# A change to a kernel

A Trainium2 kernel in Tile. Each change is traced through the code before it is run; then its result is given, and at the end why.

## The inputs

From the reference program:

~~~python
D_MODEL = 1024
BATCH = 1
SEQ = 256
DEPTH = 2
GRID_W = 64
CTX_LEN = 256
N_HEADS_A = 4
DH_A = 64
DV_A = 2 * DH_A
WIDTH_A = N_HEADS_A * DV_A
N_HEADS_B = 4
DK_B = 64
DV_B = 64
WIDTH_BK = N_HEADS_B * DK_B
WIDTH_B = N_HEADS_B * DV_B
FN_GROUPS = 4
FN_GROUP_DIM = 64
WIDTH_C = FN_GROUPS * FN_GROUP_DIM
MIX_WIDTH = WIDTH_A + WIDTH_B + WIDTH_C
PROJ_SIZES = (WIDTH_A, WIDTH_A, WIDTH_A, WIDTH_BK, WIDTH_BK, WIDTH_BK, WIDTH_B, WIDTH_B, WIDTH_C)
PROJ_WIDTH = 3 * WIDTH_A + 3 * WIDTH_BK + 2 * WIDTH_B + WIDTH_C
D_FF = 2816
CONV_W = 3
Q_BLOCK = 128
CHUNK = 64
ROPE_BASE = 10000.0
EPS = 1e-6
HEAD_DIM = 64
NORM_EPS = 1e-6
RWKV_HEADS = 8
RWKV_WIDTH = RWKV_HEADS * HEAD_DIM
RWKV_DECAY_RANK = 64
RWKV_ICLR_RANK = 64
RWKV_GATE_RANK = 128
RWKV_GN_EPS = 64e-5
NSA_Q_HEADS = 8
NSA_KV_GROUPS = 2
NSA_CMP_LEN = 32
NSA_CMP_STRIDE = 16
NSA_CMP_HIDDEN = 256
NSA_SEL_BLOCK = 64
NSA_SEL_TOPN = 16
NSA_WINDOW = 512
NSA_FORCE_SCORE = 1e9
SWA_Q_HEADS = 8
SWA_KV_HEADS = 2
def setup_inputs(seed=0):
    out = dict(first_inputs(seed))
    for name, value in second_inputs(seed + 1).items():
        if name != "x":
            out[name + "_2"] = value
    return out
def setup_inputs(seed=0):
    import zlib
    import numpy as np
    out = dict(_drawn_inputs(seed))
    spreads = {}
    factors = {'lam_qk': 3.013,
     'hgrn_norm_w': 3.938,
     'conv_b': 3.164,
     'ln2_w_2': 3.165,
     'lnf_w_2': 2.843,
     'rwkv_k_k_2': 4.699,
     'rwkv_ln_w_2': 4.182,
     'rwkv_ln_b_2': 3.779,
     'nsa_pe_k_2': 6.508,
     'swa_sinks_2': 5.327}
    for name, (base, spread) in spreads.items():
        noise = np.random.default_rng([zlib.crc32(name.encode()), seed]).standard_normal(out[name].shape)
        drawn = base * np.exp(spread * noise) if base else spread * noise
        out[name] = __import__('jax').numpy.asarray(drawn.astype(out[name].dtype))
    for name, factor in factors.items():
        out[name] = (out[name] * factor).astype(out[name].dtype)
    return out
~~~

## The kernel

This version passes the check below. Parts that the changes do not touch are left out, as marked.

~~~python
import math
from contextlib import ExitStack
import numpy as np
import concourse.bass as bass
import concourse.tile as tile
from concourse import mybir
from concourse.masks import make_identity
F32 = mybir.dt.float32
F32R = mybir.dt.float32r
BF16 = mybir.dt.bfloat16
F16 = mybir.dt.float16
I32 = mybir.dt.int32
U32 = mybir.dt.uint32
U8 = mybir.dt.uint8
F8 = mybir.dt.float8e4
AF = mybir.ActivationFunctionType
OP = mybir.AluOpType
AX = mybir.AxisListType
PSUM = bass.MemoryType.PSUM
D = 1024
KD = 8
S = 256
FF = 2816
NJ = 22
EPS = 1e-6
LEVELS = [64, 32, 16, 8, 4, 2, 1]
RLEV = [1, 2, 4, 8, 16, 32]
IN2 = 51
J_GROUPS = [(0, 8), (8, 8), (16, 6)]
def _consts():
# ... lines 31 to 40 left out
        same = (u // (2 * m)) == (t // (2 * m))
# ... lines 42 to 50 left out
    cs = np.concatenate([np.cos(a), np.sin(a)], axis=1)
# ... lines 52 to 57 left out
    pos_c = np.tile(np.arange(64), 4).astype(f)
# ... lines 59 to 98 left out
def _cols(v):
    return v.reshape(-1, 128).T
def _units(w, g=128):
    k, c = w.shape
    return w.reshape(k // 128, 128, c // g, g).transpose(2, 1, 0, 3).reshape(c // g, 128, (k // 128) * g)
_PP = {}
# ... lines 105 to 123 left out
def _pack(inp):
    pp = _pp_layout()
    P = np.empty((128, pp["n"]), np.float32)
    def put(key, arr):
        o, w = pp[key]
        P[:, o:o + w] = arr
    g = {k: np.asarray(v) for k, v in inp.items()}
    perm = np.concatenate([np.r_[j * 128:(j + 1) * 128, FF + j * 128:FF + (j + 1) * 128] for j in range(NJ)])
    for li in range(2):
# ... lines 133 to 136 left out
        put(("hgn", li), _cols(np.tile(g["hgrn_norm_w"][li], 2)))
# ... lines 138 to 197 left out
    def __init__(self, alloc, n, w, dt=F32):
        self.per, self.w = 1024 // w, w
        self.tiles = [alloc(dt)[:, :min(self.per, n - i) * w].rearrange("p (a b) -> p a b", b=w) for i in range(0, n, self.per)]
    def __getitem__(self, k):
        return self.tiles[k // self.per][:, k % self.per, :]
def weave(*streams):
    run = [[t0, i, g] for i, (t0, g) in enumerate(streams)]
    while run:
        r = min(run, key=lambda x: x[:2])
        try:
            r[0] += next(r[2])
        except StopIteration:
            run.remove(r)
class K:
    def __init__(self, ctx, tc, A):
# ... lines 213 to 215 left out
        self.cst = ctx.enter_context(tc.tile_pool(name="cst", bufs=1))
        self.ws = ctx.enter_context(tc.tile_pool(name="ws", bufs=2))
        self.dram = ctx.enter_context(tc.tile_pool(name="dram", bufs=1, space=bass.MemoryType.DRAM))
        self.ident = self.cst.tile([128, 128], F32, name="ident")
        make_identity(nc, self.ident)
        self.ones = self.cst.tile([128, 128], F32, name="ones")
        nc.vector.memset(self.ones, 1.0)
        self.pp = self.cst.tile([128, _pp_layout()["n"]], F32, name="pp")
        nc.sync.dma_start(self.pp, A["pp"])
        self.bo = self.cst.tile([128, 128], F32, name="bo")
        nc.sync.dma_start(self.bo, A["c_b"][:, 0:128])
        self.rs = ctx.enter_context(tc.tile_pool(name="rs", bufs=1, reuse_waits="tile"))
        self.eps = {}
        for v in (EPS, 1.0, 64e-5):
            t = self.cst.tile([128, 1], F32, name=f"b{len(self.eps)}")
            nc.vector.memset(t, v)
            self.eps[v] = t
    def arena(self, stack, name, **tags):
        self.ar = stack.enter_context(self.tc.tile_pool(name=name, bufs=1, reuse_waits="tile"))
        self.tags = tags
    def t(self, tag, n=None, dt=F32):
        c, bufs = self.tags[tag]
        return self.ar.tile([128, c], dt, tag=tag, bufs=bufs, name=tag)[:, :n or c]
    def a4(self, dt=F32):
        return self.t("a4", None, dt)
    def a2(self, dt=F32):
        return self.t("a2", None, dt)
    def a1(self, dt=F32):
        return self.t("a1", None, dt)
    def tn(self, n=64):
        return self.t("tn", n)
    def par(self, *key):
        o, w = _PP[key if len(key) > 1 else key[0]]
        return self.pp[:, o:o + w]
    def psum(self, stack, name, **banks):
        self.ps = stack.enter_context(self.tc.tile_pool(name=name, bufs=1, space=PSUM, reuse_waits="tile"))
        self.banks = banks
    def bank(self, tag):
        return self.ps.tile([128, 512], F32, tag=tag, bufs=self.banks[tag], name=tag)
    def mm(self):
        return self.bank("mm")
    def ax(self):
        return self.bank("ax")
    def cs(self, o, i):
        self.nc.scalar.activation(o, i, AF.Copy)
    def cv(self, o, i):
        self.nc.vector.tensor_copy(o, i)
    def raw(self, src, n, tag="raw", bufs=4):
        t = self.ws.tile([128, 1024], F32, tag=tag, bufs=bufs, name="raw")
        self.nc.sync.dma_start(t[:, :n], src)
        return t
    def unit(self, src, n=1024, eng=None):
        r = self.raw(src, n)
        h = self.ws.tile([128, 1024], F32R, tag="wh", bufs=3, name="wh")
        l = self.ws.tile([128, 1024], F32R, tag="wl", bufs=3, name="wl")
        with ExitStack() as behind:
            if self.behind:
                for ins in self.behind.pop(0):
                    behind.enter_context(self.tc.issue_after(ins))
            self.split(r[:, :n], h[:, :n], l[:, :n], eng)
        return h, l
    def split(self, x, h, l, eng=None):
        return (self.nc.scalar.activation(h, x, AF.Copy).ins,
                (eng or self.nc.vector).tensor_tensor(l, x, h.bitcast(F32), op=OP.subtract).ins)
    def mm3(self, ps, lh, ll, rh, rl, first, last):
        t = self.nc.tensor
        t.matmul(ps, lh, rh, start=first, stop=False)
        t.matmul(ps, lh, rl, start=False, stop=False)
        return t.matmul(ps, ll, rh, start=False, stop=last).ins
    def proj_f(self, u, H, L, t0, T, n=KD, c0=0):
        h, l = u
        p = self.mm()
        for k in range(n):
            c = slice(c0 + k * 128, c0 + (k + 1) * 128)
            self.mm3(p[:, :T], h[:, c], l[:, c], H[k][:, t0:t0 + T], L[k][:, t0:t0 + T], k == 0, k == n - 1)
        return p
    def rstd(self, X, t0, T):
        nc = self.nc
        p = self.ax()
        for k in range(KD):
            sq = self.a2()[:, :T]
            nc.scalar.activation(sq, X[k][:, t0:t0 + T], AF.Square)
            nc.tensor.matmul(p[:, :T], self.ones, sq, start=k == 0, stop=k == KD - 1)
        r = self.a2()[:, :T]
        nc.scalar.activation(r, p[:, :T], AF.Sqrt, bias=self.eps[EPS], scale=1.0 / D)
        nc.vector.reciprocal(r, r)
        return r
    def rsq(self, p, T):
        r = self.a2()[:, :T] if T == 512 else self.rs.tile([128, 256], F32, tag="r", bufs=2, name="r")
        self.nc.scalar.activation(r, p, AF.Sqrt, bias=self.eps[EPS], scale=1.0 / D)
        self.nc.vector.reciprocal(r, r)
        return r
    def rsqrt(self, out, x, alloc, scale, bias):
        V, n = self.nc.vector, x.shape[1]
        v, y, t = out, alloc(n), alloc(n)
        V.tensor_scalar(v, x, scale, bias, op0=OP.mult, op1=OP.add)
        V.tensor_scalar(t.bitcast(U32), v.bitcast(U32), 1, None, op0=OP.logical_shift_right)
        V.tensor_scalar(y.bitcast(U32), t.bitcast(U32), -1.0, float(0x5f3759df), op0=OP.mult, op1=OP.add)
        V.tensor_scalar(v, v, -0.5, None, op0=OP.mult)
        for i in range(3):
            V.tensor_tensor(t, y, y, op=OP.mult)
            V.tensor_tensor(t, t, v, op=OP.mult)
            V.scalar_tensor_tensor(out if i == 2 else y, t, 1.5, y, op0=OP.add, op1=OP.mult)
            yield 0.5
# ... lines 320 to 340 left out
    def norm_split(self, X, t0, T, streams, H, L, r=None):
# ... lines 342 to 365 left out
MT = 1.5
MN = "h3"
MORD = [0, 1, 6, 7, 4, 5, 2, 3]
class Squares:
    def __init__(self, kk, T):
        self.kk, self.T, self.n = kk, T, 0
    def add(self, x, scale=1.0):
        kk = self.kk
        sq = kk.a2()[:, :self.T]
        kk.nc.scalar.activation(sq, x, AF.Square, scale=scale)
# ... lines 376 to 384 left out
class Rows:
    def __init__(self, kk, pool):
        self.kk, self.rs = kk, pool
        self.x = [pool.tile([128, D], F32, name=f"row{tt}") for tt in range(2)]
    def col(self):
        return self.rs.tile([128, 1], F32, tag="ss", bufs=8, name="ss")
    def add(self, tt, ps, scale, w, xw):
        kk, nc = self.kk, self.kk.nc
        cs = [slice(hf * 512, hf * 512 + 512) for hf in range(2)]
# ... lines 394 to 406 left out
    def table(self, ins):
        t = self.col()
        with self.kk.tc.issue_after(ins):
            self.kk.nc.scalar.activation(t, self.kk.eps[1.0], AF.Sqrt)
    def parts(self):
        return [Big(lambda dt: self.rs.tile([128, 1024], dt, tag="hl", bufs=4, name="hl"), KD, 256, F32R) for _ in range(2)]
    def diag(self, r):
        d = self.rs.tile([128, 128], F32, tag="dg", bufs=2, name="dg")
        return d, self.kk.nc.vector.tensor_scalar(d, self.kk.ident, r, None, op0=OP.mult).ins
    def last(self, part, ps, scale, w, scratch):
        kk, nc = self.kk, self.kk.nc
        wr, *xw = scratch
        nc.sync.dma_start(wr, w.to_broadcast([128, D]))
        H, L = self.parts()
# ... lines 421 to 423 left out
        for tt in range(2):
            ts = slice(tt * 128, tt * 128 + 128)
            d, di = self.diag(self.add(tt, ps, scale, wr, xw[tt]))
            for half in range(2):
                p = kk.bank("tp") if tt else ps[0, half]
                for j in range(4):
                    k = half * 4 + j
                    nc.tensor.matmul(p[:, j * 128:j * 128 + 128], xw[tt][:, k * 128:k * 128 + 128], d, start=True, stop=True)
                pv = p.rearrange("p (a b) -> p a b", b=128)
                h, l = (x.tiles[half][:, :, ts] for x in (H, L))
                ins = nc.scalar.activation(h, pv, AF.Copy).ins
                lows.append((l, pv, h))
# ... lines 436 to 438 left out
        kk.behind = [(), (ins, low), (ins, low)]
        return H, L
    def final(self, part, ps, w, scratch, out):
        kk, nc = self.kk, self.kk.nc
# ... lines 443 to 456 left out
def first_block(kk, new_x, dbg):
    nc, tc, A = kk.nc, kk.tc, kk.A
    V, SC, PE, GP = nc.vector, nc.scalar, nc.tensor, nc.gpsimd
    ctx = ExitStack()
    cst = ctx.enter_context(tc.tile_pool(name="a_cst", bufs=1))
    banks = ExitStack()
    kk.psum(banks, "psA", mm=2, ax=3, s=2, tp=1)
    kk.arena(ctx, "arA", a4=(1024, 25), a2=(512, 6), a1=(256, 4), tn=(16, 6), ls=(8, 6), ST=(512, 2), sq=(256, 2), e=(512, 4),
             aT=(512, 2), aq=(128, 1), o=(512, 2))
    bo, ident = kk.bo, kk.ident
    cT = cst.tile([128, 16], F32, name="cT")
    SC.activation(cT, kk.par("c"), AF.Silu)
    mods = {}
    bias_d = None
    rp = cst.tile([128, 640], F32, name="rp")
    cos, sin, rot = rp[:, 0:256], rp[:, 256:512], rp[:, 512:640]
    cz = cst.tile([128, 8, 32], F32, name="cz")
    V.memset(cz, 0.0)
    kk.cv(cz[:, :, 0:2], cT.rearrange("p (k s) -> p k s", s=2))
    pick = ident.rearrange("p (j c) -> p j c", j=4)[:, :, 0:2]
    def ada_steps(li, sec):
        m = cst.tile([128, 8, 2], F32, name=f"mod{li}_{sec}")
# ... lines 479 to 485 left out
        r = cst.tile([128, 256], F32, tag="adr", bufs=2, name="adr")
# ... lines 487 to 493 left out
    def ada(li, sec):
        if (li, sec) not in mods:
            weave((0.0, ada_steps(li, sec)))
        return mods[li, sec]
    def scale1(li, sec, norm):
        m = ada(li, sec)
        a = cst.tile([128, 8, 2], F32, name=f"a{li}_{sec}")
        V.scalar_tensor_tensor(a, m, 1.0, kk.par(norm, li).unsqueeze(2).to_broadcast([128, 8, 2]),
                               op0=OP.add, op1=OP.mult)
        return a
    c_m = cst.tile([128, 15, 128], U8, name="c_m")
    xz = [cst.tile([128, 2, 2, 64], F32, name=f"xz{i}") for i in range(3)]
    for t in xz:
        GP.memset(t, 0.0)
    def half1(t, sgn=0.5):
        V.tensor_scalar(t, t, sgn, 0.5, op0=OP.mult, op1=OP.add)
    def load_x(src, t0, T, eng):
        x = Big(new_x if T == 256 else kk.a4, KD, T)
        for i, t in enumerate(x.tiles):
            eng.dma_start(t, src[:, i * x.per:(i + 1) * x.per, t0:t0 + T])
        return x
    def opening(x, H, L):
# ... lines 516 to 525 left out
        for j in range(4):
            PE.matmul(p[:, j * 128:j * 128 + 128], ident[:, j * 32:j * 32 + 1].to_broadcast([128, 128]), s, start=True, stop=True)
        r = kk.a2()
        kk.cs(r, p)
        for k in range(KD):
            (GP if k % 2 else V).tensor_tensor(x[k], x[k], r, op=OP.mult)
        a, sh = (cst.tile([128, 8, 2], F32, name=n) for n in ("a0_1", "mod0_0"))
        b1 = cst.tile([128, 8], F32, name="b1")
        V.tensor_scalar(b1, kk.par("b_ada", 0)[:, 8:16], 1.0, None, op0=OP.add)
        b0, n1 = kk.par("b_ada", 0)[:, 0:8], kk.par("norm1", 0)
        pick4 = cst.tile([128, 2], F32, name="pick4")
        V.tensor_reduce(pick4, ident.rearrange("p (j c) -> p c j", j=4)[:, 0:2, :], axis=AX.X, op=OP.add)
        pz = [kk.mm(), kk.mm(), kk.bank("s"), kk.bank("s")]
        pq = kk.ax()
        def modulated(j):
            pt = kk.bank("tp")
            for i in range(2):
# ... lines 543 to 547 left out
                r = cst.tile([128, 256], F32, tag="adr", bufs=2, name="adr")[:, :128]
# ... lines 549 to 552 left out
            for i in range(2):
                xs = x[j][:, i * 256:i * 256 + 256]
                V.tensor_scalar(xs, xs, a[:, j, i:i + 1], sh[:, j, i:i + 1], op0=OP.mult, op1=OP.add)
            kk.split(x[j], H[j], L[j], GP)
        us = {}
        def products(j):
            if j % 2 == 0:
                us["z"] = kk.unit(A["w_z"][j // 2])
            if j == 0:
                us["q"] = kk.unit(A["w_in"][0, 0])
            c = slice(j % 2 * 512, j % 2 * 512 + 512)
            for tt in range(4):
                ts = slice(tt * 128, tt * 128 + 128)
                kk.mm3(pz[tt], H[j][:, ts], L[j][:, ts], us["z"][0][:, c], us["z"][1][:, c], j == 0, j == KD - 1)
            c = slice(j * 128, j * 128 + 128)
            kk.mm3(pq, us["q"][0][:, c], us["q"][1][:, c], H[j], L[j], j == 0, j == KD - 1)
# ... lines 569 to 577 left out
    for li in range(2):
# ... lines 579 to 582 left out
        H = Big(kk.a4, KD, 512, F32R)
        L = Big(kk.a4, KD, 512, F32R)
# ... lines 585 to 599 left out
        def need(n):
            while n not in have:
                yield 1.0
        def tok_group(u, tts, dst, fn, d0=0):
            us = [kk.unit(A["w_int"][li, u, kh]) for kh in range(2)]
            for tt in tts:
                ts = slice(tt * 128, (tt + 1) * 128)
                p = kk.mm()
                for k in range(KD):
                    h, l = us[k // 4]
                    c = slice(k % 4 * 256, (k % 4 + 1) * 256)
                    kk.mm3(p[:, :256], H[k][:, ts], L[k][:, ts], h[:, c], l[:, c], k == 0, k == KD - 1)
                fn(dst(tt - d0), p[:, :256])
                yield 2.6
        def rope(dst, p, o, scale=1.0):
            r = kk.a1()
            SC.activation(r, p[:, o:o + 256], AF.Copy, scale=scale)
            p2 = kk.bank("tp")
            PE.matmul(p2[:, :256], rot, r, start=True, stop=True)
            t = kk.a1()
            V.tensor_tensor(t, p2[:, :256], sin, op=OP.mult)
            nc.gpsimd.tensor_tensor(r, r, cos, op=OP.mult)
            V.tensor_tensor(dst, r, t, op=OP.add)
# ... lines 623 to 627 left out
        Q = {}
# ... lines 629 to 670 left out
        def modulation(secs, t, name=None):
            if name:
                yield from need(name)
            for i, sec in secs:
                for _ in ada_steps(i, sec):
                    yield t
                have.add(f"mod{i}_{sec}")
        g = z
        kf = Big(kk.a4, 4, T)
        def recurrence():
# ... lines 681 to 694 left out
                def lsig(dst, src, sgn):
                    a = kk.a2()
                    SC.activation(a, src, AF.Abs)
                    SC.activation(a, a, AF.Exp, scale=-1.0)
                    SC.activation(a, a, AF.Ln, bias=kk.eps[1.0])
                    V.tensor_scalar(dst, src, sgn, 0.0, op0=OP.mult, op1=OP.min)
                    V.tensor_tensor(dst, dst, a, op=OP.subtract)
# ... lines 702 to 706 left out
            def softlog(a):
                with tc.issue_after(first.ins):
                    SC.activation(a, a, AF.Abs)
                    SC.activation(a, a, AF.Exp, scale=-1.0)
                    SC.activation(a, a, AF.Ln, bias=kk.eps[1.0])
# ... lines 712 to 725 left out
            for j in range(4):
                p = kk.ax()
                for tt in tts:
                    PE.transpose(p[:, tt * 128:(tt + 1) * 128], kt[tt][:, j * 128:j * 128 + 128], ident)
                kk.cv(kf[j], p[:, T0:512])
                yield 1.0
            yield from need("d1")
            dec = kk.tn(16)
            c_e = kk.a1()
            nc.sync.dma_start(c_e, A["c_r"][:, 2048:2304])
# ... lines 736 to 743 left out
            for n in range(4):
                for dr, order in ((0, [0, 1, 2, 3]), (1, [1, 0, 3, 2])):
# ... lines 746 to 759 left out
                    new = cst.tile([128, 2, 64], F32, tag=f"st{dr}{n}", name="st")
# ... lines 761 to 770 left out
            for fc in range(2):
                GP.tensor_tensor(kfs[fc], kf[fc], kf[2 + fc], op=OP.add)
            gs_ = []
            for i in range(2):
                h, l = kk.a4(F32R), kk.a4(F32R)
                x = g.tiles[i].rearrange("p a b -> p (a b)")
                kk.cs(h, x)
                GP.tensor_tensor(l, x, h.bitcast(F32), op=OP.subtract)
                gs_.append((h, l))
            if not last:
# ... lines 781 to 783 left out
            for n, (fc, tp, dr) in enumerate(blocks):
                E = Es[n] = []
                p = None
                for i in range(5):
                    if i:
                        SC.activation(E[q][:, :, half * 128:half * 128 + 128], p.rearrange("p (a b) -> p a b", b=128), AF.Exp)
                    if i < 4:
                        q, half = i // 2, i % 2
                        if not half:
                            if 2 * n + q > 2:
                                yield from need(f"L{2 * n + q - 3}")
                            E.append(kk.a4().rearrange("p (a b) -> p a b", b=256))
                        tt = tp * 2 + half
                        cc = slice(dr * 256 + fc * 128, dr * 256 + fc * 128 + 128)
                        w = c_r[dr][:, q * 512:q * 512 + 512]
# ... lines 799 to 805 left out
        def levels():
            yield from need("states")
            kfs = mixed["kfs"]
            for n, (fc, tp, dr) in enumerate(blocks):
                t0 = tp * 256 - T0
                tsl = slice(t0, t0 + 256)
                qf = qh[fc][:, tsl]
                if dr == 0:
                    sq_ = []
                    ps = [kk.ax(), kk.ax()]
                    for half in range(2):
                        hs = slice(t0 + half * 128, t0 + half * 128 + 128)
                        for e in range(2):
                            es = slice(e * 64, e * 64 + 64)
                            PE.matmul(ps[e][:, half * 128:half * 128 + 128], kfs[fc][es, hs], qh[fc][es, hs], start=True, stop=True)
                    yield 1.2
                    ST = kk.t("ST").rearrange("p (h e b) -> p h e b", h=2, e=2)
                    for e in range(2):
                        V.tensor_tensor(ST[:, :, e, :], ps[e][:, :256].rearrange("p (a b) -> p a b", b=128),
                                        ident[:].unsqueeze(1).to_broadcast([128, 2, 128]), op=OP.mult)
                yield from need(f"E{n}")
                E = Es.pop(n)
                s_ = kk.t("sq")
                GP.tensor_tensor(s_, E[1][:, 3, :], qf, op=OP.mult)
                sq_.append(s_)
                a, b = (0, 1) if dr == 0 else (1, 0)
                def scaled(l):
                    m = LEVELS[l]
                    ev = E[l // 4][:, l % 4, :].rearrange("p (n two m) -> p n two m", two=2, m=m)
                    kv = kf[dr * 2 + fc][:, tsl].rearrange("p (n two m) -> p n two m", two=2, m=m)
                    (GP if l % 2 else V).tensor_tensor(ev[:, :, a, :], ev[:, :, a, :], kv[:, :, a, :], op=OP.mult)
                    for e in range(2):
                        es = slice(e * 64, e * 64 + 64)
                        x4, q4 = (t[es].rearrange("p (h n two m) -> p h n two m", h=2, two=2, m=m)[:, :, :, b, :]
                                  for t in (E[l // 4][:, l % 4, :], qf))
                        V.tensor_tensor(xz[l % 3][es, :, e, :].rearrange("p h (n m) -> p h n m", m=m), x4, q4, op=OP.mult)
                scaled(0)
                for l, m in enumerate(LEVELS):
                    yield 0.6
                    p = kk.ax()
                    for half in range(2):
                        PE.matmul(p[:, half * 128:half * 128 + 128], E[l // 4][:, l % 4, half * 128:half * 128 + 128],
                                  xz[l % 3][:, half].rearrange("p e t -> p (e t)"), start=True, stop=True)
                    if l < 6:
                        scaled(l + 1)
                    yield 0.6
                    V.copy_predicated(ST.rearrange("p h e (n two m) -> p (h e) n two m", two=2, m=m)[:, :, :, b, :],
                                      c_m[:, dr * 7 + l, :].rearrange("p (n two m) -> p n two m", two=2, m=m)[:, :, b, :]
                                      .unsqueeze(1).to_broadcast([128, 4, 64 // m, m]),
                                      p[:, :256].rearrange("p (q n m) -> p q n m", q=4, m=m))
# ... lines 856 to 860 left out
                p = kk.ax()
                for half in range(2):
                    tt = tp * 2 + half
                    hs = slice(half * 128, half * 128 + 128)
                    es_ = [slice(0, 64), slice(64, 128)]
                    drs = [d for d in range(2) if st[d, tt] is not None]
                    for e in range(2):
                        h = fc * 2 + e
                        PE.matmul(p[es_[e], hs], ih[tt][:, h * 64:h * 64 + 64], ST[:, half, e, :], start=True, stop=not drs)
                    for d in drs:
                        for e in range(2):
                            PE.matmul(p[es_[e], hs], st[d, tt][es_[e], fc, :], sq_[d][es_[e], hs], start=False, stop=d == drs[-1])
                yield 1.2
                kk.cv(qf, p[:, :256])
                if n == len(blocks) - 1:
                    have.add("rec")
        def fourier():
            nonlocal bias_d
            yield from need("uf")
            four = mixed["four"] = uf.tiles[0].rearrange("p (s o) t -> p s o t", o=2)
            c_f = kk.a4()
            nc.sync.dma_start(c_f, A["c_dft"][:, 0:1024])
# ... lines 883 to 886 left out
            for s in ([1] if last else [0, 1]):
# ... lines 888 to 899 left out
                for ob in range(2):
                    p = kk.bank("s")
                    for fc in range(2):
                        PE.matmul(p[:, :256], wf[:, fc, ob * 128:ob * 128 + 128], y[:, fc, :], start=fc == 0, stop=fc == 1)
                    kk.cs(four[:, s - T0 // 256, ob, :], p[:, :256])
                yield 4.0
            have.add("four")
            if not last:
                bias_d = make_bias(kk)
        catH, catL = [None] * 8, [None] * 8
        def attention():
# ... lines 911 to 915 left out
            ls = kk.t("ls")
            V.tensor_reduce(ls[:, 0:2], lp, axis=AX.X, op=OP.add)
            SC.activation(ls[:, 0:2], ls[:, 0:2], AF.Exp)
            nlam = ls[:, 2:3]
# ... lines 920 to 926 left out
        def heads(*hds):
            yield from need("lam")
            nlam, subw = mixed["lam"]
            for hd in hds:
# ... lines 931 to 935 left out
                for s in ([1] if last else [1, 0]):
                    nk = 4 if s else 2
                    for qt in range(2):
                        q0 = s * 256 - T0 + qt * 128
                        qi = q0 // 128
                        sc = kk.tn(4)
                        nm, sm = sc[:, 0:2], sc[:, 2:4]
                        es = []
                        for c in range(2):
                            cs = slice(c * 64, c * 64 + 64)
                            p = kk.bank("ax" if hd > 1 else "s")
                            PE.matmul(p[:, :nk * 128], q[cs, q0:q0 + 128], k[cs, 0:nk * 128], start=True, stop=True)
                            yield 1.0 if s else 0.6
                            V.tensor_reduce(nm[:, c:c + 1], p[:, :nk * 128], axis=AX.X, op=OP.max, negate=True)
                            e = kk.t("e")[:, :nk * 128]
                            SC.activation(e, p[:, :nk * 128], AF.Exp, bias=nm[:, c:c + 1], accum_out=sm[:, c:c + 1])
                            es.append(e)
                            yield 1.6 if s else 1.0
                        V.reciprocal(sm, sm)
                        V.tensor_tensor(sm[:, 1:2], sm[:, 1:2], nlam, op=OP.mult)
                        e1, e2 = es
                        V.tensor_scalar(e1, e1, sm[:, 0:1], None, op0=OP.mult)
                        V.scalar_tensor_tensor(e1, e2, sm[:, 1:2], e1, op0=OP.mult, op1=OP.add)
                        yield 1.6 if s else 1.2
                        p = kk.bank("tp")
                        for b in range(nk):
                            PE.transpose(p[:, b * 128:b * 128 + 128], e1[:, b * 128:b * 128 + 128], ident)
                        yield 1.1 if s else 0.6
                        aT = kk.t("aT").rearrange("p (a b) -> p a b", b=128)
# ... lines 965 to 1027 left out
            def part(ob, k):
                h, l = us[ob]
                c = slice(k * 128, k * 128 + 128)
                kk.mm3(ps[ob][:, :T], h[:, c], l[:, c], catH[k], catL[k], k == MORD[0], k == MORD[-1])
# ... lines 1032 to 1059 left out
        H = Big(kk.a4, KD, T, F32R)
        L = Big(kk.a4, KD, T, F32R)
# ... lines 1062 to 1107 left out
        if not last:
            x_src = kk.dram.tile([128, KD, 512], F32, name="x1")
# ... lines 1110 to 1112 left out
    r12, r1 = (kk.rs.tile([128, 256], F32, tag="r", bufs=2, name="r") for _ in range(2))
# ... lines 1114 to 1117 left out
    SC.activation(r1, s1, AF.Sqrt, bias=kk.eps[EPS], scale=1.0 / D)
# ... lines 1119 to 1122 left out
NST = 38
GSC = 2.0 ** 14
def make_bias(kk):
    nc, A = kk.nc, kk.A
    out = kk.dram.tile([16, 128 * 383], F32, name="bias")
# ... lines 1128 to 1144 left out
def second_block(kk, xB, rows, bias_d, out, dbg, rr):
    nc, A = kk.nc, kk.A
    HL = None
    for l in range(2):
        HL = mix(kk, l, xB, rows, HL, bias_d, dbg, rr)
        if dbg is not None and f"bm{l}" in dbg:
            for tt in range(2):
                nc.sync.dma_start(dbg[f"bm{l}"][tt * 128:tt * 128 + 128, :], rows.x[tt])
        HL = peer(kk, l, rows, HL, out, dbg)
        if dbg is not None and f"bp{l}" in dbg:
            for tt in range(2):
                nc.sync.dma_start(dbg[f"bp{l}"][tt * 128:tt * 128 + 128, :], rows.x[tt])
def mix(kk, l, xB, rows, HL, bias_d, dbg, rr):
    nc, tc, A = kk.nc, kk.tc, kk.A
    V, SC, PE, GP = nc.vector, nc.scalar, nc.tensor, nc.gpsimd
    bo, ident = kk.bo, kk.ident
    ctx = ExitStack()
    pj = ctx.enter_context(tc.tile_pool(name=f"bpj{l}", bufs=1, reuse_waits="tile"))
    cb = pj.tile([128, 1192], F32, name="cb")
# ... lines 1164 to 1171 left out
    H, L = HL or rows.parts()
# ... lines 1173 to 1182 left out
    def by_token():
        yield from need("qs")
        for tt in range(2):
            for half in range(2):
                p = kk.bank("tp")
                for j in range(4):
                    PE.transpose(p[:, j * 128:j * 128 + 128], xB[half * 4 + j][:, tt * 128:tt * 128 + 128], ident)
                kk.cs(rows.x[tt][:, half * 512:half * 512 + 512], p)
                yield 4.0
    have = set()
    def need(*names):
        while not all(n in have for n in names):
            yield 1.0
    def pf(b, eng=None):
        return kk.proj_f(kk.unit(A["w_in2"][l, b], eng=eng), H, L, 0, 256)
    def v4(t, n=4):
        return t.rearrange("p (a b) -> p a b", a=n)
    def sig(dst, src, bias=None):
        SC.activation(dst, src, AF.Tanh, scale=0.5, **({} if bias is None else {"bias": bias}))
    def half1(t, eng=None):
        (eng or V).tensor_scalar(t, t, 0.5, 0.5, op0=OP.mult, op1=OP.add)
    T = {}
# ... lines 1205 to 1207 left out
    def shifted(b0, n, dst):
        zt = v4(kk.a4())
        for i in range(n):
            kk.cs(zt[:, i, :], pf(b0 + i)[:, :256])
            yield 2.6
        d = v4(kk.a4())
        V.tensor_tensor(d[:, :n, 1:], zt[:, :n, :255], zt[:, :n, 1:], op=OP.subtract)
        V.tensor_scalar(d[:, :n, 0:1], zt[:, :n, 0:1], -1.0, None, op0=OP.mult)
        for i in range(n):
            V.scalar_tensor_tensor(dst[:, i, :], d[:, i, :], kk.par("mu", l)[:, b0 + i:b0 + i + 1], zt[:, i, :],
                                   op0=OP.mult, op1=OP.add)
    def dense():
        yield from shifted(12, 2, zwg)
        have.add("zwg")
        for n, b0 in (("zk", 4), ("zr", 0), ("zv", 8)):
            yield from shifted(b0, 4, T[n])
            have.add(n)
        kv = T["kv"] = v4(kk.a4())
        for i in range(4):
            kk.cs(kv[:, i, :], pf(18 + i)[:, :256])
            yield 3.5
        have.add("kv")
        qn = T["qn"] = v4(kk.a4())
        for i in range(4):
# ... lines 1232 to 1269 left out
    BR = ((1, "ob"), (2, "oc"), (0, "oa"))
# ... lines 1271 to 1290 left out
    def attention():
        yield from need("kv")
        kct = kk.t("nt", 16)
        V.memset(kct, 0.0)
        vcp = kk.t("vcp").rearrange("p (a b) -> p a b", b=64)
        hT = []
        for nm, src in (("k", T["kv"][:, 0, :]), ("v", T["kv"][:, 1, :])):
            rhs = kk.t("nS")[:, :480].rearrange("p (a b) -> p a b", b=30)
            pe = kk.par("pe_" + nm, l)
            for g in range(2):
                p = kk.bank("s")
                PE.matmul(p[:, :256], sel[:, g * 128:g * 128 + 128], src, start=True, stop=True)
                for e in range(2):
                    for hf in range(2):
                        pv = p[es_[e], hf * 16:hf * 16 + 240].rearrange("p (b q e) -> p q b e", q=8, e=2)
                        hs = slice(hf * 8, hf * 8 + 8)
                        V.tensor_tensor(rhs[es_[e], hs, g * 15:g * 15 + 15], pv[:, :, :, e],
                                        pe[es_[e], hs].unsqueeze(2).to_broadcast([64, 8, 15]), op=OP.add)
            ph = kk.bank("s")
            for u in range(4):
                w = kk.raw(A["c" + nm + "1"][l, :, u * 1024:(u + 1) * 1024], 1024)
                for j in range(4):
                    PE.matmul(ph[0:30, :256], rhs[:, u * 4 + j, :], w[:, j * 256:j * 256 + 256],
                              start=u == 0 and j == 0, stop=u == 3 and j == 3)
                yield 2.5
            t = kk.t("n1")
            SC.activation(t[0:30, :], ph[0:30, :256], AF.Gelu)
            hT.append(t)
        for nm, t in zip("kv", hT):
            p = kk.bank("s")
            for hb in range(2):
                PE.transpose(p[:, hb * 32:hb * 32 + 30], t[0:30, hb * 128:hb * 128 + 128], ident[0:30, 0:30])
            hid = kk.t("nt", 60).rearrange("p (a b) -> p a b", b=30)
            kk.cv(hid, p[:, :64].rearrange("p (a b) -> p a b", b=32)[:, :, :30])
            w2 = kk.t("n1")[:, :128].rearrange("p (a b) -> p a b", b=64)
            nc.sync.dma_start(w2, A["c" + nm + "2"][l].rearrange("p (a b) -> p a b", b=64))
            p = kk.bank("s")
            if nm == "k":
                for g in range(2):
                    for hb in range(2):
                        PE.matmul(p[g * 64:g * 64 + 64, :15], w2[:, hb, :], hid[:, hb, g * 15:g * 15 + 15], start=hb == 0, stop=hb == 1)
                kk.cv(kct[:, :15], p[:, :15])
            else:
                hr = kk.t("n1").rearrange("p (a b c d) -> p a b c d", a=2, b=2, c=4)
                V.memset(hr, 0.0)
                for hb in range(2):
                    for g in range(2):
                        kk.cv(hr[:, hb, g, :, :15], hid[:, hb, g * 15:g * 15 + 15].unsqueeze(1).to_broadcast([128, 4, 15]))
                for hb in range(2):
                    PE.matmul(p[:, :64], hr[:, hb].rearrange("p a b c -> p (a b c)"), w2[:, hb, :], start=hb == 0, stop=hb == 1)
                cv = kk.t("nt", 64)
                kk.cv(cv, p[:, :64])
# ... lines 1343 to 1346 left out
        def get_bias(i0):
            out = []
            for i in range(2):
                t = kk.a4()
                out.append(v4(t))
                nc.sync.dma_start(out[i], bias_d[:, (i0 + i) * 4:(i0 + i) * 4 + 4, :])
            return out
        yield from need("qn")
        ks, kw, qn, vt = T["kv"][:, 2, :], T["kv"][:, 3, :], T["qn"], T["vt"]
        bias = get_bias(0)
        ob = v4(kk.a4())
        for qt in range(2):
# ... lines 1359 to 1369 left out
            m8 = kk.t("nt", 8)
            V.tensor_reduce(m8, scf, axis=AX.X, op=OP.max)
            V.tensor_scalar(m8, m8, -1e20, None, op0=OP.max)
            V.tensor_tensor(scf, scf, m8.unsqueeze(2).to_broadcast([128, 8, 16]), op=OP.subtract)
            SC.activation(scf, scf, AF.Exp)
            V.tensor_reduce(m8, scf, axis=AX.X, op=OP.add)
            V.tensor_scalar(m8, m8, 1e-30, None, op0=OP.max)
            V.reciprocal(m8, m8)
# ... lines 1378 to 1380 left out
            p = kk.bank("tp")
            PE.transpose(p[:, :128], scf.rearrange("p a b -> p (a b)"), ident)
            pcT = kk.t("n1")[:, :128]
            kk.cs(pcT, p[:, :128])
            po = kk.bank("tp")
            for i in range(4):
                for g in range(2):
# ... lines 1388 to 1391 left out
                    pv = p.rearrange("p (a b) -> p a b", a=2)[:, :, :nk]
                    s = kk.t("nS").rearrange("p (a b) -> p a b", a=2)
                    V.scalar_tensor_tensor(s[:, :, :nk], pv, 0.125, bias[h // 4][:, h % 4, bsl].unsqueeze(1).to_broadcast([128, 2, nk]),
                                           op0=OP.mult, op1=OP.add)
                    sc = kk.t("nt", 4)
                    nm, sm = sc[:, 0:2], sc[:, 2:4]
                    V.tensor_reduce(nm, s[:, :, :nk], axis=AX.X, op=OP.max, negate=True)
                    for br in range(2):
                        SC.activation(s[:, br, :nk], s[:, br, :nk], AF.Exp, bias=nm[:, br:br + 1], accum_out=sm[:, br:br + 1])
                    V.reciprocal(sm, sm)
                    V.tensor_tensor(sm, sm, gv[:, h, 1:3], op=OP.mult)
                    V.tensor_tensor(s[:, :, :nk], s[:, :, :nk], sm.unsqueeze(2).to_broadcast([128, 2, nk]), op=OP.mult)
                    p = kk.bank("tp")
                    for br in range(2):
                        for b in range(nb):
                            j = br * nb + b
                            PE.transpose(p[:, j * 128:j * 128 + 128], s[:, br, b * 128:b * 128 + 128], ident)
                    pT = kk.t("nT").rearrange("p (a b) -> p a b", b=128)
                    kk.cs(pT[:, :2 * nb], p[:, :2 * nb * 128].rearrange("p (a b) -> p a b", b=128))
                    o = po[es_[g], i * 128:i * 128 + 128]
                    for br in range(2):
                        for b in range(nb):
                            PE.matmul(o, vt[:, b, br * 128 + g * 64:br * 128 + g * 64 + 64], pT[:, br * nb + b, :],
                                      start=br == 0 and b == 0, stop=False)
                    PE.matmul(o, vcp[:, h, :], pcT, start=False, stop=True)
                    yield 3.5
# ... lines 1418 to 1423 left out
        for qt in range(2):
# ... lines 1425 to 1429 left out
            for i in range(4):
                s = kk.t("nS").rearrange("p (a b) -> p a b", a=2)
                sc = kk.t("nt", 4)
                nm, sm = sc[:, 0:2], sc[:, 2:4]
                snk = sinks.rearrange("p (g i) -> p i g", g=2)[:, i, :]
                for g in range(2):
# ... lines 1436 to 1467 left out
    def recurrence():
# ... lines 1469 to 1494 left out
        SC.activation(Pp, sg, AF.Exp, scale=-ce)
        SC.activation(sg, sg, AF.Exp, scale=ce)
# ... lines 1497 to 1506 left out
        for half in range(2):
# ... lines 1508 to 1515 left out
        V.tensor_tensor(zk, zk, kx, op=OP.mult)
# ... lines 1517 to 1520 left out
        def AR(hp):
            return ARt[hp // 2][:, hp % 2]
# ... lines 1523 to 1529 left out
        V.tensor_tensor(be, kq, av, op=OP.mult)
        V.tensor_tensor(be, be, sg, op=OP.mult)
        ka = kq
        V.tensor_tensor(ka, zk, sg, op=OP.mult)
        yield 3.5
        LB = kk.a4().rearrange("p (c a t) -> p c a t", c=4, a=4)
# ... lines 1536 to 1539 left out
        def MK(c):
            return MKt[c // 2][:, c % 2]
# ... lines 1542 to 1563 left out
        def lev(i):
            return m_lev[:, i * 64:i * 64 + 64].unsqueeze(1).to_broadcast([128, 16, 64])
        V.tensor_tensor(Tn, Lf, lev(0), op=OP.mult)
        V.tensor_tensor(Tn, idb, Tn, op=OP.subtract)
        V.tensor_tensor(Tt, idb, Tt, op=OP.subtract)
        for i in range(1, 6):
            Lb = kk.a4().rearrange("p (u t) -> p u t", u=16)
            GP.tensor_tensor(Lb, Lf, lev(i), op=OP.mult)
            Z = kk.a4().rearrange("p (u t) -> p u t", u=16)
# ... lines 1573 to 1596 left out
        for nm, src in (("v", zv), ("k", ka), ("b", be)):
# ... lines 1598 to 1613 left out
        for half in range(2):
# ... lines 1615 to 1619 left out
        S_ = None
        pcv = pc.rearrange("p (a c) -> p a c", c=4)
        def q4(p):
            return p[:, :256].rearrange("p (a b) -> p a b", b=64)
        for c in range(4):
            p = kk.ax()
            for hp in range(4):
                for e in range(2):
                    E = es_[e]
# ... lines 1629 to 1640 left out
            if c < 3:
                p = kk.ax()
                for hp in range(4):
                    for e in range(2):
                        E = es_[e]
# ... lines 1646 to 1656 left out
            for hp in range(4):
                for e in range(2):
                    E = es_[e]
# ... lines 1660 to 1665 left out
            if c < 3:
                S_ = Sn
            yield 8.0
        oa = y
        for half in range(2):
# ... lines 1671 to 1690 left out
    H = Big(kk.a4, KD, 256, F32R)
    L = Big(kk.a4, KD, 256, F32R)
# ... lines 1693 to 1697 left out
    def part(k, tt, hf):
        h, lo = us[k]
        ts = slice(tt * 128, tt * 128 + 128)
        d = slice(hf * 512, hf * 512 + 512)
        return kk.mm3(acc[tt, hf], H[k][:, ts], L[k][:, ts], h[:, d], lo[:, d], k == 0, k == KD - 1)
# ... lines 1703 to 1708 left out
    def tail(tt):
        for hf in range(2):
            for k in (6, 7):
                ins = part(k, tt, hf)
        return ins
    HL = rows.last(tail, acc, 0.5, A["rows"][2 + l:3 + l], [kk.a4() for _ in range(3)])
    ctx.close()
    return HL
def peer(kk, l, rows, HL, out, dbg):
    nc, tc, A = kk.nc, kk.tc, kk.A
    V, SC, PE, GP = nc.vector, nc.scalar, nc.tensor, nc.gpsimd
    ident = kk.ident
    ctx = ExitStack()
    pj = ctx.enter_context(tc.tile_pool(name=f"pp{l}", bufs=1, reuse_waits="tile"))
    iota = pj.tile([128, 128], F32, name="iota")
    nc.sync.dma_start(iota, A["c_b"][:, 1280:1408])
    iob = pj.tile([128, 128], BF16, name="iob")
    nc.vector.tensor_copy(iob, iota)
    kk.psum(ctx, f"psP{l}", mm=2, ax=2, s=2, tp=2)
    H, L = HL
    i1T = pj.tile([128, 256], BF16, name="i1T")
    i2T = pj.tile([128, 256], BF16, name="i2T")
    gp = pj.tile([128, 256, 2], F16, name="gp")
    stp = ctx.enter_context(tc.tile_pool(name=f"ps{l}", bufs=3, reuse_waits="tile"))
    stash = {}
    far = {}
    def u_phase(c2, eng=None):
# ... lines 1736 to 1741 left out
        s = stp.tile([128, 512], F32, tag="st", bufs=2, name="st")
# ... lines 1743 to 1745 left out
        if c2 < NST:
            far[c2] = kk.dram.tile([128, 512], F32, name=f"far{l}_{c2}")
# ... lines 1748 to 1750 left out
    def fetch(c2):
        if c2 in far:
            s = stp.tile([128, 512], F32, tag="sr", bufs=3, name="sr")
            nc.sync.dma_start(s, far[c2])
            stash[c2] = s
    rx = ExitStack()
    rt = rx.enter_context(tc.tile_pool(name=f"rt{l}", bufs=1, reuse_waits="tile"))
    skt = rt.tile([128, 16, 128], F32, name="skt")
    nc.sync.dma_start(skt, A["subk"][l].rearrange("p (a b) -> p a b", b=128))
    sc = [rt.tile([128, 16, 128], F32, name=f"sc{tt}") for tt in range(2)]
    for q4 in range(4):
        ps = [kk.ax(), kk.ax()]
        for j in range(4):
            b = q4 * 4 + j
            p = kk.proj_f(kk.unit(A["wq"][l, b]), H, L, 0, 256)
            qsb = rt.tile([128, 256], F32, tag="qsb", bufs=3, name="qsb")
# ... lines 1767 to 1771 left out
    NEG = -3.0e38
    def top16(src, vals, idx):
        V.max(vals[:, 0:8], src)
        V.max_index(idx[:, 0:8], vals[:, 0:8], src)
        V.match_replace(src, vals[:, 0:8], src, NEG)
        V.max(vals[:, 8:16], src)
        V.max_index(idx[:, 8:16], vals[:, 8:16], src)
    nu = 0
    for tt in range(2):
        vals = rt.tile([128, 16, 16], F32, tag="vals", name="vals")
        idx = rt.tile([128, 16, 16], U32, tag="idx", name="idx")
# ... lines 1783 to 1787 left out
        idf = rt.tile([128, 16, 16], F32, tag="idf", name="idf")
        kk.cv(idf, idx)
        cand = rt.tile([128, 8, 16, 16], F32, tag="cand", name="cand")
# ... lines 1791 to 1793 left out
        score = rt.tile([128, 8, 16], F32, tag="score", name="score")
        fl = rt.tile([128, 8, 16], U32, tag="fl", name="fl")
# ... lines 1796 to 1802 left out
        for j in range(2):
            ku = rt.tile([128, 8, 16], U32, tag="ku", name="ku")
# ... lines 1805 to 1808 left out
            kf = rt.tile([128, 8, 16], F32, tag="kf", name="kf")
# ... lines 1810 to 1813 left out
            r = rt.tile([128, 8, 16], F32, tag=f"ie{j}", name="ie")
            V.tensor_reduce(r, cand, axis=AX.X, op=OP.add)
            fin.append(r)
        ge = rt.tile([128, 8, 16], F32, tag="ge", name="ge")
        V.tensor_tensor(ge, score, score[:, :, 0:1].to_broadcast([128, 8, 16]), op=OP.subtract)
        SC.activation(ge, ge, AF.Exp)
        gs = rt.tile([128, 8], F32, tag="gsum", name="gsum")
        V.tensor_reduce(gs, ge, axis=AX.X, op=OP.add)
# ... lines 1822 to 1830 left out
        g = rt.tile([128, 128], F32, tag="gt", name="gt")
# ... lines 1832 to 1835 left out
    wk = ctx.enter_context(tc.tile_pool(name=f"pk{l}", bufs=2, reuse_waits="tile"))
    a = wk.tile([128, 256, 128], F8, tag="oA", bufs=1, name="oA")
    def build_g(q, G, tg):
# ... lines 1839 to 1842 left out
        eq = wk.tile([128, 16, 32], BF16, tag="eq", name="eq")
        V.tensor_tensor(eq, i1T[:, ts].unsqueeze(2).to_broadcast([128, 16, 32]),
                        iob[:, q * 32:q * 32 + 32].unsqueeze(1).to_broadcast([128, 16, 32]), op=OP.is_equal)
        b = wk.tile([128, 16, 2, 32], F16, tag="oB", name="oB")
# ... lines 1847 to 1850 left out
        for t8 in range(2):
# ... lines 1852 to 1856 left out
            gt = wk.tile([128, 32, 8], F32, tag="gt8", name="gt8")
# ... lines 1858 to 1864 left out
    def advance(new=None):
        for x in list(building):
            if next(x, 1):
                building.remove(x)
        if new is not None:
            next(new)
            building.append(new)
    acc = {}
    BO = [[i + i // 7] + ([i + i // 7 + 1] if i % 7 == 6 else []) for i in range(16)]
    def v_phase(c2, G):
        s = stash.pop(c2)
        i = (c2 * 2) % 32
        m = stp.tile([128, 512], F32, tag="sm", bufs=1, name="sm")
        V.scalar_tensor_tensor(m, s, 1.0 / GSC, G[:, i:i + 2, :].rearrange("p a b -> p (a b)"), op0=OP.mult, op1=OP.mult)
        ah = wk.tile([128, 512], F32R, tag="ah", name="ah")
        al = wk.tile([128, 512], F32R, tag="al", name="al")
        kk.split(m, ah, al, GP if c2 < NST else None)
        us = []
        def part(j, tt, hf):
            c = c2 * 2 + j
            o = slice(j * 256 + tt * 128, j * 256 + tt * 128 + 128)
            if (tt, hf) not in acc:
                acc[tt, hf] = kk.bank("s" if tt else "ax")
            d = slice(hf * 512, hf * 512 + 512)
            return kk.mm3(acc[tt, hf], ah[:, o], al[:, o], us[j][0][:, d], us[j][1][:, d], c == 0, c == 127)
# ... lines 1890 to 1895 left out
    G = wk.tile([128, 32, 256], F32, tag="G", name="G")
# ... lines 1897 to 1906 left out
    for q in range(4):
        Gn = wk.tile([128, 32, 256], F32, tag="G", name="G") if q < 3 else None
# ... lines 1909 to 1917 left out
        G = Gn
    def tail(tt):
        for hf in range(2):
            for j in range(2):
                ins = part(j, tt, hf)
        return ins
    free = wk.tile([128, 32, 256], F32, tag="G", name="free").rearrange("p (a b) c -> p a (b c)", b=4)
    scratch = [free[:, i, :] for i in range(3)]
    if l == 0:
        HL = rows.last(tail, acc, 1.0, A["rows"][1:2], scratch)
    else:
        rows.final(tail, acc, A["rows"][4:5], scratch, out)
        HL = None
    ctx.close()
    return HL
def build(tc, A, out, dbg=None, stages=("A", "B")):
    with ExitStack() as ctx:
        kk = K(ctx, tc, A)
        nc = tc.nc
        xp = ctx.enter_context(tc.tile_pool(name="xp", bufs=1, side="right", reuse_waits="tile"))
        new_x = lambda dt: xp.tile([128, 1024], dt, tag="x", bufs=2, name="xB")
# ... lines 1939 to 1949 left out
        if "B" in stages:
            rows = Rows(kk, ctx.enter_context(tc.tile_pool(name="rows", bufs=1, side="right", reuse_waits="tile")))
            second_block(kk, xB, rows, bias_d, out, dbg, rr)
def kernel(**inputs):
# ... lines 1954 to 1957 left out
    for name, a in {**_pack(inputs), **_consts()}.items():
        a = np.ascontiguousarray(a)
        arrays[f"in_{name}"] = a
        A[name] = nc.dram_tensor(f"in_{name}", a.shape, mybir.dt.from_np(a.dtype), kind="ExternalInput").ap()
    out = nc.dram_tensor("out_0", (S, D), F32, kind="ExternalOutput").ap()
# ... lines 1963 to 1967 left out
~~~

## The check

Each version is built for the chip and then run in the instruction-level simulator with its race detector on. The run must end, and the outputs must be finite and agree with the reference within bounds. A version can fail by a data race, a semaphore race, a deadlock, NaN or inf, wrong values, a read of memory that it has not written, or a refusal by the build. The simulator fills memory that was never written with NaN and refuses most reads of bytes that still belong to an earlier tile. Tile gives a tile its slot at its first write; tiles of one tag take their slots in the order in which the code first writes them, while other ready work may be reordered; a deadlock over slots is found when the kernel is built. The race detector takes semaphore waits and drains, with what follows from them, as order. Queue order serves between TensorE's matmuls and transposes, except in the row-tile case below; on another engine it does not order a compute instruction's write after an earlier compute instruction's read, whatever the distance. It also counts as data races, when nothing orders them, two engines on one PSUM bank and 32-partition quadrant, reads included; two matmuls from different row tiles of one tiling mode into one bank and quadrant; and two Pool instructions in which different Q7 cores both read or both write the same 16 partitions, the cores being counted from each operand's start partition. A wait on an engine's compute instruction covers its earlier compute instructions. Most reads of SBUF or PSUM bytes last written under another tensor's name are refused, padding included.

## Change 1, to the kernel above

~~~diff
--- before.py
+++ after.py
@@ -502,9 +502,7 @@
                                op0=OP.add, op1=OP.mult)
         return a
     c_m = cst.tile([128, 15, 128], U8, name="c_m")
-    xz = [cst.tile([128, 2, 2, 64], F32, name=f"xz{i}") for i in range(3)]
-    for t in xz:
-        GP.memset(t, 0.0)
+    xz = [cst.tile([128, 2, 64], F32, name=f"xz{i}") for i in range(3)]
     def half1(t, sgn=0.5):
         V.tensor_scalar(t, t, sgn, 0.5, op0=OP.mult, op1=OP.add)
     def load_x(src, t0, T, eng):
@@ -834,18 +832,17 @@
                     ev = E[l // 4][:, l % 4, :].rearrange("p (n two m) -> p n two m", two=2, m=m)
                     kv = kf[dr * 2 + fc][:, tsl].rearrange("p (n two m) -> p n two m", two=2, m=m)
                     (GP if l % 2 else V).tensor_tensor(ev[:, :, a, :], ev[:, :, a, :], kv[:, :, a, :], op=OP.mult)
-                    for e in range(2):
-                        es = slice(e * 64, e * 64 + 64)
-                        x4, q4 = (t[es].rearrange("p (h n two m) -> p h n two m", h=2, two=2, m=m)[:, :, :, b, :]
-                                  for t in (E[l // 4][:, l % 4, :], qf))
-                        V.tensor_tensor(xz[l % 3][es, :, e, :].rearrange("p h (n m) -> p h n m", m=m), x4, q4, op=OP.mult)
+                    x4, q4 = (t.rearrange("p (n two m) -> p n two m", two=2, m=m)[:, :, b, :] for t in (E[l // 4][:, l % 4, :], qf))
+                    V.tensor_tensor(xz[l % 3].rearrange("p h (n m) -> p (h n) m", m=m), x4, q4, op=OP.mult)
                 scaled(0)
                 for l, m in enumerate(LEVELS):
                     yield 0.6
                     p = kk.ax()
                     for half in range(2):
-                        PE.matmul(p[:, half * 128:half * 128 + 128], E[l // 4][:, l % 4, half * 128:half * 128 + 128],
-                                  xz[l % 3][:, half].rearrange("p e t -> p (e t)"), start=True, stop=True)
+                        for e in range(2):
+                            es = slice(e * 64, e * 64 + 64)
+                            PE.matmul(p[:, half * 128 + e * 64:half * 128 + e * 64 + 64], E[l // 4][es, l % 4, half * 128:half * 128 + 128],
+                                      xz[l % 3][es, half], start=True, stop=True)
                     if l < 6:
                         scaled(l + 1)
                     yield 0.6
~~~

### Trace

1. The diff, hunk by hunk.
 - Hunk 1: the three `xz` tiles shrink from `[128, 2, 2, 64]` (1024 bytes per partition) to `[128, 2, 64]` (512 bytes), in pool `a_cst`. The loop `GP.memset(t, 0.0)` goes.
 - Hunk 2a, in `scaled(l)`: two VectorE multiplies, one per 64-partition half `es`, become one over 128 partitions. It reads `E[l // 4][:, l % 4, :]` and `qf` and writes `xz[l % 3]`.
 - Hunk 2b, in the level loop: two matmuls per level (K=128, M=128, N=128) become four (K=64, M=128, N=64), all into the one tile `p = kk.ax()`. No pool tag, bank count or yield changes.

2. Hunk 1: does any byte of `xz` stay unwritten now that the memset is gone? The old layout needed zeros, since each half `e` wrote only its own column block and the matmul contracted over all 128 partitions. The new write is `xz[l % 3].rearrange("p h (n m) -> p (h n) m", m=m)`, which covers 128 partitions and 2*64 columns. The tile has exactly 128 columns, so every element is written before the matmul of that level. Trips: `scaled(0)` fills `xz0` before the first matmul; `scaled(1)` fills `xz1`; `scaled(2)` fills `xz2`; `scaled(3)` fills `xz0` again. No stale or NaN column is reached.

3. With the memset go its waits, GpSimd to VectorE. The first writer of each `xz` is now VectorE, and the reader is TensorE under the same tile name. Tile derives the read-after-write and, on slot reuse by `scaled(3)`, the write-after-read from tile accesses. Rewriting a tile is not a new allocation, so no slot wait arises. This closes on the printed accesses alone.

4. Hunk 2a: do the shapes agree? `E[l // 4][:, l % 4, :]` is `[128, 256]`, and `qf` is `qh[fc][:, tsl]` with `tsl` of width 256. At m=64: `(n two m)` gives n=2, and slicing `b` gives `[128, 2, 64]`. The output gives h=2, n=1, so `[128, 2, 64]`. At m=8 both sides are `[128, 16, 8]`. At m=1 both are `[128, 128, 1]`. All agree.

5. Is the element order kept? Old: for half h, block n, column `h*128 + e*64 + n*m + i`, from input `h*128 + n*2m + b*m + i`. New: flat block index `h*(64/m) + n` on both sides, and 128 input columns per half hold exactly 64/m blocks. The merge of `(h n)` is contiguous, since h steps 64 and n steps m. The same values land.

6. Operand rules for that multiply: SBUF to SBUF, fp32, both inputs starting at partition 0. VectorE's quadrant condition on two SBUF inputs is therefore not touched. The neighbouring write to `ev[:, :, a, :]` lies on the other half index, so `b` columns are not disturbed; here too tile tracking covers the GpSimd case.

7. Hunk 2b, arithmetic. Old: output column `e*64 + t` of half `half` summed `E[p, s] * xz[p, half, e, t]`, nonzero only for p in `es`. New: the matmul takes `E[l // 4][es, l % 4, half * 128:half * 128 + 128]` (64 x 128) and `xz[l % 3][es, half]` (64 x 64). The product is 128 x 64 into columns `half*128 + e*64`. Same sums, same place, so the later `c_m` predicate copy reads `p[:, :256]` with q = (half, e) as before.

8. Flags: four matmuls with `start=True, stop=True` share one bank. Each clears written-bits over the bank, but none accumulates onto another, and data is kept. Columns 0-63, 64-127, 128-191 and 192-255 are disjoint. No numeric loss comes from the flags.

9. Row tiles: at which array rows do these four run? For e=0 both operands start at partition 0 with K=64, so the row tile is rows 0-63. For e=1 they start at 64, so rows 64-127. The Trainium skill's TensorE page says the row position comes from where the operands start in SBUF. The mode is the same (64 rows by 128 columns).

10. Where do they write? Trip l=0, half=0: e=0 writes `p[:, 0:64]`, e=1 writes `p[:, 64:128]`. Both cover partitions 0-127, hence all four quadrants, and both are in the single 2 KiB bank behind `p`, a `[128, 512]` F32 tile. Trip half=1 repeats this at columns 128-191 and 192-255. Middle level l=3 and last l=6 do the same. The columns are disjoint, but the Trainium skill's PSUM page says different row tiles may not access one bank at the same time, and that writes from different row tiles of one tiling mode into one bank and quadrant raise a collision.

11. Does anything order the e=0 matmul before the e=1 one? They are adjacent on TensorE with no VectorE read between them; `copy_predicated` comes only after all four. Tile leaves two TensorE instructions to queue order, and that order does not serve across row tiles of one mode. No wait comes from operand dependencies either: both need the same `E` and `xz` producers, and neither consumes the other's output. The pair is unordered under the stated check.

12. Contrast with other K=64 pairs in the same function. The `kfs[fc][es, hs]` products go to `ps[e]`, two separate `ax` banks. The closing products write `p[es_[e], hs]`, where e=0 and e=1 use different partition quadrants. The old level matmul was K=128, with no row tiles. Only the new pair has both one bank and one set of quadrants.

13. Remaining places. The `ax` tag still takes one slot per level, so slot order and deadlock exposure are unchanged. `a_cst` shrinks by 1536 bytes per partition. fp32 stationary slices starting at partitions 0 and 64 are legal positions. Part of `levels` is left out, but the level loop around the edit is printed in full.

14. Weighing: the new values are right, the tiles are fully written and the shapes fit. The one fault is certain on every schedule: row tiles 0-63 and 64-127 write one bank and quadrant with only queue order between them, first met at level 0 of the first block. The forecast is that the race detector reports a PSUM conflict.

Verdict before the run: it fails with a data race (chance of passing: 4 in 100).

### Result

The version failed with a data race.

~~~text
PsumBankConflict: PSUM bank conflict (core 0): PE WRITE(ax_1476) and the earlier PE WRITE(ax_1476) both use PSUM bank 2, partitions 0-31, and nothing orders them: the earlier instruction is PE instruction #835 and engine PE is only synchronized with PE instructions through #782. PSUM collision: two Tensor Engine matmuls from different row tiles (stationary operands at SBUF partitions 0 and 64, tiling mode 64x128) write the same PSUM bank quadrant (partitions 0-127 and 0-127) without ordering. The PE array runs different row tiles of one tiling mode concurrently; on trn2 this is NRT error 1004 (PSUM_COLLISION) at 4 or more fp32 columns per matmul and silently wrong sums at 1-2 columns.
Prior Instruction I-1477 :  PE Matmult wait:S[Activation_49]>=75 out=[dt.float32@ax_1476_set:[[512, 128], [1, 64]]] in=[dt.float32@xz0_102_set:[[128, 64], [1, 64]], dt.float32@a4_1348_set:[[1024, 64], [1, 128]]] start_tensor_calc=True stop_tensor_calc=True tile_size=(64, 128) tile_position=(0, 0) 
Current Instruction I-1478 :  PE Matmult out=[dt.float32@ax_1476_set+64:[[512, 128], [1, 64]]] in=[dt.float32@xz0_102_set+8192:[[128, 64], [1, 64]], dt.float32@a4_1348_set+65536:[[1024, 64], [1, 128]]] start_tensor_calc=True stop_tensor_calc=True tile_size=(64, 128) tile_position=(64, 0) 
~~~

## Trying a fix

Steps 9 to 11 found it: I-1477 and I-1478 are the e=0 and e=1 matmuls of one half, at `ax_1476_set` and 64 columns on, positions (0, 0) and (64, 0). A repair can give each `e` its own bank; ordering alone would need a wait or an explicit drain, and K=128 would need the zeros back.

~~~diff
--- before.py
+++ after.py
@@ -838,17 +838,18 @@
                 for l, m in enumerate(LEVELS):
                     yield 0.6
-                    p = kk.ax()
+                    p = [kk.ax(), kk.ax()]
                     for half in range(2):
                         for e in range(2):
                             es = slice(e * 64, e * 64 + 64)
-                            PE.matmul(p[:, half * 128 + e * 64:half * 128 + e * 64 + 64], E[l // 4][es, l % 4, half * 128:half * 128 + 128],
+                            PE.matmul(p[e][:, half * 64:half * 64 + 64], E[l // 4][es, l % 4, half * 128:half * 128 + 128],
                                       xz[l % 3][es, half], start=True, stop=True)
                     if l < 6:
                         scaled(l + 1)
                     yield 0.6
-                    V.copy_predicated(ST.rearrange("p h e (n two m) -> p (h e) n two m", two=2, m=m)[:, :, :, b, :],
-                                      c_m[:, dr * 7 + l, :].rearrange("p (n two m) -> p n two m", two=2, m=m)[:, :, b, :]
-                                      .unsqueeze(1).to_broadcast([128, 4, 64 // m, m]),
-                                      p[:, :256].rearrange("p (q n m) -> p q n m", q=4, m=m))
+                    for e in range(2):
+                        V.copy_predicated(ST[:, :, e, :].rearrange("p h (n two m) -> p h n two m", two=2, m=m)[:, :, :, b, :],
+                                          c_m[:, dr * 7 + l, :].rearrange("p (n two m) -> p n two m", two=2, m=m)[:, :, b, :]
+                                          .unsqueeze(1).to_broadcast([128, 2, 64 // m, m]),
+                                          p[e][:, :128].rearrange("p (q n m) -> p q n m", q=2, m=m))
                     if l in (3, 6):
                         have.add(f"L{2 * n + l // 6}")
~~~

Each bank now has one row tile as its writer, and the next tenant waits for the `copy_predicated` that read it. Both copies take `[128, 2, 64 // m, m]` on all operands. The new risk is two `ax` tiles of three held over a yield beside other streams; each tile's read depends on its own matmuls and on earlier writes of `ST` and `c_m`, so no circular wait is expected. The output now has three free dimensions, as the mask already had. Left-out lines might read `p`, which seems unlikely. Chance of passing: 85 in 100.

The patched version passed the check.

The pass confirms that a bank per `e` removes the conflict, with no second fault behind it in the simulator; the patched version was not run on a chip. The patch cures the fault and keeps the compact `xz` tiles and the single multiply. It gives up one bank: each level now holds two of the three `ax` banks across a yield, and needs two predicated copies. The try guessed that left-out lines do not read `p`.

## Why change 1 failed

The deciding rule, from the Trainium skill's PSUM page and the message, is that different row tiles of one mode may not write one bank and quadrant at the same time; disjoint columns do not help. Before the change, one K=128 matmul per `half` formed no row tiles.

A chip would be harmed: the message gives error 1004 at 4 or more fp32 columns per matmul, and these write 64.

The trace in hindsight. Steps 9 to 11 decided it, and they hold. Recounted: three tiles losing 512 bytes give the 1536 of step 13, and step 7's 64 x 64 moving operand and its columns hold. Step 13's "printed in full" is false: five lines after `copy_predicated` are left out. The patch prints the first two, `if l in (3, 6):` and its `have.add`, inside the level loop; the other three stay unseen. Nothing decisive rests on it. The failing run stopped at the conflict and left the element order of step 5 untested; the patched version keeps that multiply and agrees with the reference. Of step 7 it bears out the products, not the old columns, since each `e` now has its own bank.

To carry over. When matmuls take their operands from different partition ranges, as after a full-height matmul is split into halves, check whether they are different row tiles of one mode that write the same PSUM bank and quadrant; disjoint columns and TensorE queue order do not make that safe.
